# A change to a kernel

A Trainium2 kernel in Tile for eight cores. Each change is traced through the code before it is run; then its result is given, and at the end why.

## The inputs

From the reference program:

~~~python
D_MODEL = 1024
BATCH = 1
SEQ = 256
DEPTH = 2
HEAD_DIM = 64
BLK = 128
H_SB = 4
DIL_PATTERNS = ((128, 1), (512, 4), (2048, 16))
H_PER_DIL = 2
H_DIL = H_PER_DIL * len(DIL_PATTERNS)
H_SWA_Q = 6
H_SWA_KV = 2
SWA_WINDOW = 128
N_BUCKETS = 32
MAX_REL_DIST = 2048
N_SOFT_HEADS = H_DIL + H_SWA_Q
D_FF = 2816
RMS_EPS = 1e-6
ADA_CHUNKS = 9
IN_SPLITS = (H_SB * HEAD_DIM, H_SB * HEAD_DIM, H_SB * HEAD_DIM,
             H_DIL * HEAD_DIM, H_DIL * HEAD_DIM, H_DIL * HEAD_DIM,
             H_SWA_Q * HEAD_DIM, H_SWA_KV * HEAD_DIM, H_SWA_KV * HEAD_DIM,
             D_MODEL, D_MODEL, D_MODEL)
D_IN = sum(IN_SPLITS)
kernel_name = 'hybrid_sb_dilated_swa_macaron'
_drawn_inputs = setup_float32
def setup_float32(seed: int = 0) -> dict:
    key = jax.random.key(0)
    ks = jax.random.split(key, 18)
    f32 = jnp.float32
    nrm = lambda k, shape, scale: jax.random.normal(k, shape, f32) * scale
    return {
        'x': nrm(ks[0], (BATCH, SEQ, D_MODEL), 1.0),
        'c': nrm(ks[1], (BATCH, D_MODEL), 1.0),
        'w_ada': nrm(ks[2], (DEPTH, D_MODEL, ADA_CHUNKS * D_MODEL), 0.5 * D_MODEL ** -0.5),
        'b_ada': nrm(ks[3], (DEPTH, ADA_CHUNKS * D_MODEL), 0.02),
        'norm_gain': 1.0 + nrm(ks[4], (DEPTH, 3, D_MODEL), 0.05),
        'w_ffn_gate': nrm(ks[5], (DEPTH, 2, D_MODEL, D_FF), D_MODEL ** -0.5),
        'w_ffn_up': nrm(ks[6], (DEPTH, 2, D_MODEL, D_FF), D_MODEL ** -0.5),
        'w_ffn_down': nrm(ks[7], (DEPTH, 2, D_FF, D_MODEL), D_FF ** -0.5),
        'w_in': nrm(ks[8], (DEPTH, D_MODEL, D_IN), D_MODEL ** -0.5),
        'w_br_sb': nrm(ks[9], (DEPTH, H_SB * HEAD_DIM, D_MODEL), (H_SB * HEAD_DIM) ** -0.5),
        'w_br_dil': nrm(ks[10], (DEPTH, H_PER_DIL * HEAD_DIM, D_MODEL), (H_PER_DIL * HEAD_DIM) ** -0.5),
        'w_br_swa': nrm(ks[11], (DEPTH, H_SWA_Q * HEAD_DIM, D_MODEL), (H_SWA_Q * HEAD_DIM) ** -0.5),
        'w_out': nrm(ks[12], (DEPTH, D_MODEL, D_MODEL), D_MODEL ** -0.5),
        'sinks': nrm(ks[13], (DEPTH, H_SWA_Q), 0.5),
        'rel_bias': nrm(ks[14], (N_BUCKETS, N_SOFT_HEADS), 0.5),
        'final_gain': 1.0 + nrm(ks[15], (D_MODEL,), 0.05),
    }
def setup_float32(seed=0):
    import zlib
    import numpy as np
    out = dict(_drawn_inputs(seed))
    spreads = {}
    factors = {'norm_gain': 2.844, 'sinks': 8.0}
    for name, (base, spread) in spreads.items():
        noise = np.random.default_rng([zlib.crc32(name.encode()), seed]).standard_normal(out[name].shape)
        drawn = base * np.exp(spread * noise) if base else spread * noise
        out[name] = __import__('jax').numpy.asarray(drawn.astype(out[name].dtype))
    for name, factor in factors.items():
        out[name] = (out[name] * factor).astype(out[name].dtype)
    return out
def setup_inputs():
    return {k: jnp.asarray(v).astype(jnp.bfloat16) for k, v in setup_float32(0).items()}
~~~

## The kernel

This version passes the check below.

~~~python
import math
import numpy as np
import ml_dtypes
import concourse.bass as bass
from concourse import mybir
BF = mybir.dt.bfloat16
F32 = mybir.dt.float32
I32 = mybir.dt.int32
AF = mybir.ActivationFunctionType
OP = mybir.AluOpType
AX = mybir.AxisListType
G8 = [list(range(8))]
ALLC = ("core_a", "core_b", "hbm")
NEG = -1.0e9
EPS = 1e-6
ET = mybir.EngineType
ENGS = {ET.PE, ET.DVE, ET.Activation, ET.Pool, ET.SP}
FCH = (128, 128, 96)
XL = 1.8
NBANK = 6
DEP = mybir.DependencyInfo(mybir.DependencyClass.Sync, mybir.DependencyReason.DATA)
def input_shard_spec():
    return {
        "c": (None, ALLC),
        "w_ada": (None, ALLC, None),
        "w_ffn_gate": (None, None, None, ALLC),
        "w_ffn_up": (None, None, None, ALLC),
        "w_ffn_down": (None, None, ALLC, None),
    }
def _bucket(n):
    n = np.asarray(n)
    nf = np.maximum(n, 1).astype(np.float32)
    large = 16 + (np.log(nf / np.float32(16)) / np.float32(math.log(2048 / 16)) * np.float32(16)).astype(np.int32)
    return np.where(n < 16, n, np.minimum(large, 31))
def _constants():
    bf = ml_dtypes.bfloat16
    oh = np.zeros((8, 33, 4, 384), np.float32)
    flag = np.zeros((8, 128, 8), np.float32)
    for core in range(8):
        dil = core < 2
        for i in range(384):
            rel = 255 - i
            for u, g in enumerate((0, 2, 1)):
                if dil:
                    w, d = ((128, 1), (512, 4), (2048, 16))[g]
                    ok = rel >= 0 and rel % d == 0 and rel <= w
                else:
                    ok = g == 0 and 0 <= rel <= 127
                oh[core, int(_bucket(rel)) if ok else 32, u, i] = 1.0
            if rel < 1:
                oh[core, 32, 3, i] = 1.0
        flag[core, :, 0] = 0.0 if dil else -1.0e30
        flag[core, :, 1] = 1.0 if dil else 0.0
        flag[core, :, 2] = 0.0 if dil else 1.0
        flag[core, :, 3] = NEG if dil else 0.0
        flag[core, 0:64, 4] = 1.0
        flag[core, 64:128, 4] = -0.5
        flag[core, :, 5] = 0.125
        flag[core, :, 6] = 1.0
        flag[core, 0:64, 7] = 0.125
        flag[core, 64:128, 7] = 1.0
    idn = np.eye(128, dtype=np.float32)
    mats = np.stack([idn, idn[::-1]], axis=1).astype(bf)
    return oh.reshape(8, 33, 1536).astype(bf), flag, mats
def _rev(a):
    step, n = a.ap[-1]
    return bass.AP(tensor=a.tensor, offset=a.offset + (n - 1) * step, ap=[*[list(z) for z in a.ap[:-1]], [-step, n]])
def kernel(tc, ins, outs):
    nc = tc.nc
    oh_n, flag_n, mats_n = _constants()
    oh_d = nc.inline_tensor(oh_n, name="c_onehot")
    flag_d = nc.inline_tensor(flag_n, name="c_flag")
    mats_d = nc.inline_tensor(mats_n, name="c_mats")
    toep = nc.dram_tensor("toep", [1536], BF, kind="Internal")
    pid = nc.partition_id()
    sl = (pid + 6) % 8
    nt = sl // 6
    kv = sl // 3
    is7 = sl // 7
    f0 = pid * 128
    V = nc.vector
    S_ = nc.scalar
    flight, depth = [], [3]
    def load(out, in_):
        i = nc.sync.dma_start(out=out, in_=in_)
        if len(flight) >= depth[0]:
            tc.add_manual_dep(i.ins, flight[-depth[0]].ins.name, DEP, reason="pace")
        flight.append(i)
        return i
    def small(out, in_):
        nc.scalar.dma_start(out=out, in_=in_)
    with tc.sbuf_pool(name="w", bufs=1) as wp, tc.sbuf_pool(name="f", bufs=2) as fp, \
            tc.sbuf_pool(name="ad", bufs=2) as adp, tc.sbuf_pool(name="a", bufs=2) as ap, \
            tc.sbuf_pool(name="h", bufs=4) as hp, tc.psum_pool(name="ps", bufs=6) as pp, \
            tc.psum_pool(name="pb", bufs=1) as pbig, tc.manual_schedule(engines=ENGS):
        def bank(name, dt=F32):
            return pp.tile([128, 512 if dt == F32 else 1024], dt, tag="bank", name=name)
        def big(name):
            return pbig.tile([128, 1024], F32, tag="big", name=name)
        warm = wp.tile([1, 2], F32, name="warm")
        V.memset(warm[:], 0.0)
        S_.activation(warm[:, 1:2], warm[:, 0:1], AF.Tanh)
        cs = wp.tile([128, 1], BF, name="cs")
        load(cs[:], ins["c"].rearrange("o p -> p o"))
        ada = {0: adp.tile([128, 9216], BF, tag="ada", name="ada0")}
        def load_ada(l, a, b):
            for i in range(a, b):
                load(ada[l][:, i * 1024:(i + 1) * 1024], ins["w_ada"][l, :, i * 1024:(i + 1) * 1024])
        load_ada(0, 0, 2)
        mats = wp.tile([128, 2, 128], BF, name="mats")
        small(mats[:], mats_d[:])
        idn, anti = mats[:, 0, :], mats[:, 1, :]
        bad = wp.tile([72, 2, 128], BF, name="bad")
        small(bad[:], ins["b_ada"].rearrange("l (n p) -> n l p", p=128))
        gn = wp.tile([56, 128], BF, name="gn")
        small(gn[0:48, :], ins["norm_gain"].rearrange("l j (n p) -> (l j n) p", p=128))
        small(gn[48:56, :], ins["final_gain"].rearrange("(n p) -> n p", p=128))
        xo = wp.tile([128, 2, 128], BF, name="xo")
        small(xo[:], ins["x"][0].rearrange("(t p) n -> p t n", p=128)[:, :, bass.ds(f0, 128)])
        wg, wu, wd, win, wb, wo = {}, {}, {}, {}, {}, {}
        def load_gu(l, f):
            wg[l, f] = fp.tile([128, 8, 352], BF, tag="wg", name=f"wg{l}{f}")
            wu[l, f] = fp.tile([128, 8, 352], BF, tag="wu", name=f"wu{l}{f}")
            for w_, s_ in ((wg, "w_ffn_gate"), (wu, "w_ffn_up")):
                src = ins[s_][l, f].rearrange("(k p) n -> p k n", p=128)
                for a, b in ((0, 3), (3, 6), (6, 8)):
                    load(w_[l, f][:, a:b], src[:, a:b])
        def load_d(l, f):
            wd[l, f] = fp.tile([128, 3, 1024], BF, tag="wd", name=f"wd{l}{f}")
            for k in range(2):
                load(wd[l, f][:, k, :], ins["w_ffn_down"][l, f, 128 * k:128 * k + 128])
            load(wd[l, f][0:96, 2, :], ins["w_ffn_down"][l, f, 256:352])
        def load_attn(l):
            wi = ins["w_in"][l].rearrange("(k p) n -> p k n", p=128)
            w = win[l] = wp.tile([128, 8, 960], BF, name=f"win{l}")
            offs = [
                (0, sl * 64 + 1920 - nt * 1536), (64, sl * 64 + nt * 512),
                (128, kv * 64 + 2304 - nt * 1280 + is7 * 64), (192, sl * 64 + 256 + nt * 640),
                (256, pid * 64 + 1024), (320, pid * 64 + 1408),
                (384, kv * 64 + 2432 - nt * 1024 + is7 * 64), (448, sl * 64 + 512 + nt * 768), (512, pid * 64 + 1792),
            ]
            for d, o in offs:
                load(w[:, :, d:d + 64], wi[:, :, bass.ds(o, 64)])
            for b in range(3):
                for a in (0, 4):
                    load(w[:, a:a + 4, 576 + 128 * b:704 + 128 * b], wi[:, a:a + 4, bass.ds(f0 + 2560 + 1024 * b, 128)])
        def load_out(l):
            a = wb[l] = wp.tile([128, 8, 128], BF, name=f"wb{l}")
            cols = bass.ds(f0, 128)
            load(a[0:64, 0:2], ins["w_br_dil"][l].rearrange("(h d) n -> d h n", d=64)[:, :, cols])
            load(a[0:64, 2:8], ins["w_br_swa"][l].rearrange("(h d) n -> d h n", d=64)[:, :, cols])
            load(a[64:128, 2:6], ins["w_br_sb"][l].rearrange("(h d) n -> d h n", d=64)[:, :, cols])
            wo[l] = wp.tile([128, 8, 128], BF, name=f"wo{l}")
            for k in (0, 4):
                load(wo[l][:, k:k + 4], ins["w_out"][l].rearrange("(k p) n -> p k n", p=128)[:, k:k + 4, cols])
        load_gu(0, 0)
        load_d(0, 0)
        def attn_consts():
            fr = wp.tile([1, 1536], BF, name="fr")
            for g in range(4):
                pf = bank("pf")
                nc.tensor.matmul(pf[0:1, 0:384], rb[:, g:g + 1], oh[:, g * 384:(g + 1) * 384], start=True, stop=True)
                V.tensor_scalar(out=fr[:, g * 384:(g + 1) * 384], in0=pf[0:1, 0:384], scalar1=8.0, scalar2=None, op0=OP.mult)
            nc.gpsimd.dma_start(out=toep[:].unsqueeze(0), in_=fr[:])
            V.tensor_scalar(out=snf[:], in0=snk[:], scalar1=flag[:, 2:3], scalar2=flag[:, 3:4], op0=OP.mult, op1=OP.add)
            V.tensor_scalar(out=snf8[:], in0=snf[:], scalar1=8.0, scalar2=None, op0=OP.mult)
        ones_c = wp.tile([128, 1], BF, name="ones_c")
        V.memset(ones_c[:], 1.0)
        ones8 = wp.tile([8, 128], F32, name="ones8")
        V.memset(ones8[:], 1.0)
        halft = wp.tile([128, 256], F32, name="halft")
        V.memset(halft[:], 0.5)
        idf = wp.tile([128, 128], F32, name="idf")
        Fs = [wp.tile([128, 130], F32, name="F0"), wp.tile([128, 258], F32, name="F1")]
        for h in range(2):
            V.memset(Fs[h][:, 128 * (h + 1):128 * (h + 1) + 1], 1.0)
        csf = wp.tile([128, 4], F32, name="csf")
        sc = wp.tile([128, 2], BF, name="sc")
        S_.activation(csf[:, 0:1], cs[:], AF.Tanh, scale=0.5)
        V.tensor_scalar(out=csf[:, 1:2], in0=csf[:, 0:1], scalar1=0.5, scalar2=0.5, op0=OP.mult, op1=OP.add)
        V.tensor_tensor(out=csf[:, 2:3], in0=csf[:, 1:2], in1=cs[:], op=OP.mult)
        V.tensor_copy(out=sc[:, 0:1], in_=csf[:, 2:3])
        V.tensor_tensor(out=csf[:, 3:4], in0=csf[:, 2:3], in1=sc[:, 0:1], op=OP.subtract)
        V.tensor_copy(out=sc[:, 1:2], in_=csf[:, 3:4])
        flag = wp.tile([128, 8], F32, name="flag")
        rb = wp.tile([33, 4], BF, name="rb")
        oh = wp.tile([33, 1536], BF, name="oh")
        snk = wp.tile([128, 2], BF, name="snk")
        snf = wp.tile([128, 2], F32, name="snf")
        snf8 = wp.tile([128, 2], F32, name="snf8")
        Bt = wp.tile([128, 4, 256], BF, name="Bt")
        small(flag[:], flag_d[bass.ds(pid, 1)].rearrange("o p f -> (o p) f"))
        small(oh[:], oh_d[bass.ds(pid, 1)].rearrange("o p f -> (o p) f"))
        V.memset(rb[:], 0.0)
        V.memset(rb[32:33, :], NEG)
        for g, ho in enumerate(((sl + 6) % 12, pid + 4, pid + 2)):
            small(rb[0:32, g:g + 1], ins["rel_bias"][:, bass.ds(ho, 1)])
        for l in range(2):
            small(snk[:, l:l + 1], ins["sinks"][l:l + 1, bass.ds(sl % 6, 1)].broadcast_to([128, 1]))
        modf = wp.tile([128, 2, 72], F32, name="modf")
        mown = wp.tile([128, 2, 9], F32, name="mown")
        badT = wp.tile([128, 144], F32, name="badT")
        def mod_send(l, a, b):
            n = b - a
            pm = bank("pm")
            for i, c in enumerate(range(a, b)):
                nc.tensor.matmul(pm[:, 2 * i:2 * i + 2], ada[l][:, c * 128:(c + 1) * 128], sc[:], start=True, stop=True)
            ms = wp.tile([128, n], F32, name=f"ms{l}{a}")
            V.tensor_reduce(ms[:], pm[:, 0:2 * n].rearrange("p (f two) -> p f two", two=2), axis=AX.X, op=OP.add)
            mr = wp.tile([128, 8, n], F32, name=f"mr{l}{a}")
            with tc.collective(replica_groups=G8, shared_outs=[mr[:]], sems=1, stream="M") as cc:
                inc = cc.remote_dma_broadcast_einops(mr[:], ms[:], remote_sem=cc.sems[0], repeat="R p f -> S p R f")
                cc.wait_inc(cc.sems[0], inc, acquire=[mr[:]])
            return mr
        def mod_recv(mr, l, a, b):
            n = b - a
            ma = wp.tile([128, n], F32, name=f"ma{l}{a}")
            V.tensor_reduce(ma[:], mr[:].rearrange("p r f -> p f r"), axis=AX.X, op=OP.add)
            V.tensor_tensor(out=modf[:, l, a:b], in0=ma[:], in1=badT[:, l * 72 + a:l * 72 + b], op=OP.add)
            v = modf[:, l, a:b].rearrange("p (c r) -> p c r", r=8)
            V.tensor_copy(out=mown[:, l, a // 8:b // 8].unsqueeze(2), in_=v[:, :, bass.ds(pid, 1)])
        mr0 = mod_send(0, 0, 16)
        pb = bank("pb", BF)
        for l in range(2):
            nc.tensor.transpose(pb[:, l * 72:(l + 1) * 72], bad[:, l, :], idn[0:72, 0:72])
        nc.tensor.transpose(pb[:, 144:200], gn[:], idn[0:56, 0:56])
        V.tensor_copy(out=badT[:], in_=pb[:, 0:144])
        gown = wp.tile([128, 7], F32, name="gown")
        gall = wp.tile([128, 7, 8], F32, name="gall")
        V.tensor_copy(out=gall[:], in_=pb[:, 144:200].rearrange("p (a r) -> p a r", r=8))
        V.tensor_scalar(out=gown[:].unsqueeze(2), in0=gall[:, :, bass.ds(pid, 1)], scalar1=2.0, scalar2=None, op0=OP.mult)
        V.tensor_copy(out=idf[:], in_=idn)
        px = bank("px", BF)
        xs = []
        for h in range(2):
            nc.tensor.transpose(px[:, h * 128:(h + 1) * 128], xo[:, h, :], idn)
        for h in range(2):
            x0 = hp.tile([128, 128], F32, name="xT")
            V.tensor_copy(out=x0[:], in_=px[:, h * 128:(h + 1) * 128])
            xs.append(x0)
        s1 = wp.tile([128, 6], F32, name="s1")
        m2h = wp.tile([128, 6], F32, name="m2h")
        half = wp.tile([128, 3], F32, name="half")
        V.memset(half[:], 0.25)
        V.memset(half[:, 1:2], 0.5)
        def mod_own(l, a, b):
            mv = mown[:, l].rearrange("p (j t) -> p j t", t=3)
            j0, j1 = (a // 8 + 1) // 3, (b // 8 + 1) // 3
            i = slice(l * 3 + j0, l * 3 + j1)
            if j1 > j0:
                V.scalar_tensor_tensor(out=s1[:, i].unsqueeze(2), in0=mv[:, j0:j1, 1:2], scalar=1.0, in1=gown[:, i].unsqueeze(2), op0=OP.add, op1=OP.mult)
            j0, j1 = a // 24, b // 24
            i = slice(l * 3 + j0, l * 3 + j1)
            if j1 > j0:
                V.tensor_tensor(out=m2h[:, i].unsqueeze(2), in0=mv[:, j0:j1, 2:3], in1=half[:, j0:j1].unsqueeze(2), op=OP.mult)
        mod_recv(mr0, 0, 0, 16)
        mod_own(0, 0, 16)
        def st(ops, after="", out="", lat=0.0, get=0, put=0, big=0):
            return (ops.split(), after.split(), out, lat, get, put, big)
        def gather(x, pay, name, bufs, h):
            sq = hp.tile([128, 128], BF, name="sq")
            S_.activation(sq[:], x[:], AF.Square)
            W = pay.shape[-1]
            H = hp.tile([128, 8, W], BF, name=name, bufs=bufs)
            with tc.collective(replica_groups=G8, shared_outs=[H[:]], sems=1, stream=f"h{h}") as cc:
                inc = cc.remote_dma_broadcast_einops(H[:], pay[:], remote_sem=cc.sems[0], repeat="R p f -> S p R f")
                cc.wait_inc(cc.sems[0], inc, acquire=[H[:]])
            yield st("P.07 A.2", "x", "ss", lat=1.4, get=1, put=1)
            pq = bank("pq")
            nc.tensor.matmul(pq[0:1, 0:128], ones_c[:], sq[:], start=True, stop=True)
            sr = hp.tile([1, 128], F32, name="sr")
            S_.activation(sr[:], pq[0:1, 0:128], AF.Copy, bias=128 * EPS)
            ss = hp.tile([8, 128], F32, name="ss")
            with tc.collective(replica_groups=G8, shared_outs=[ss[:]], sems=1, stream=f"s{h}") as cc:
                inc = cc.remote_dma_broadcast_einops(ss[:], sr[:], remote_sem=cc.sems[0], repeat="R p f -> S (R p) f")
                cc.wait_inc(cc.sems[0], inc, acquire=[ss[:]])
            return H, ss
        def m0_col(l, jj):
            pay = hp.tile([128, 130], BF, name="pay")
            V.tensor_copy(out=pay[:, 128:130], in_=mown[:, l, 3 * jj:3 * jj + 1].broadcast_to([128, 2]))
            return pay
        def gather_h(x, pay, l, jj, h):
            i = l * 3 + jj
            V.tensor_scalar(out=pay[:, 0:128], in0=x[:], scalar1=s1[:, i:i + 1], scalar2=None, op0=OP.mult)
            return (yield from gather(x, pay, "H", 3, h))
        def col_scale(ss):
            yield st("P.1", "ss", "pc", get=1)
            pc = bank("pc")
            nc.tensor.matmul(pc[:, 0:1], ss[:], ones8[:, 0:1], start=True, stop=True)
            yield st("V.95", "pc", "rc", put=1)
            z = pc[:, 0:1]
            y = hp.tile([128, 5], F32, name="rc")
            V.tensor_scalar(out=y[:, 0:1].bitcast(I32), in0=z.bitcast(I32), scalar1=-0.5, scalar2=float(0x5F3759DF), op0=OP.mult, op1=OP.add)
            V.scalar_tensor_tensor(out=y[:, 1:2], in0=z, scalar=y[:, 0:1], in1=y[:, 0:1], op0=OP.mult, op1=OP.mult)
            V.scalar_tensor_tensor(out=y[:, 2:3], in0=y[:, 1:2], scalar=3.0, in1=y[:, 0:1], op0=OP.subtract, op1=OP.mult)
            V.scalar_tensor_tensor(out=y[:, 3:4], in0=z, scalar=y[:, 2:3], in1=y[:, 2:3], op0=OP.mult, op1=OP.mult)
            V.scalar_tensor_tensor(out=y[:, 4:5], in0=y[:, 3:4], scalar=12.0, in1=y[:, 2:3], op0=OP.subtract, op1=OP.mult)
            y = y[:, 4:5]
            return y
        def row_scale(y):
            yield st("P.25 A.16", "rc", "rs", get=1, put=1)
            pr = bank("pr")
            nc.tensor.matmul(pr[:, 0:128], y.broadcast_to([128, 128]), idf[:], start=True, stop=True)
            rs = hp.tile([128, 128], F32, name="rs")
            S_.copy(rs[:], pr[:, 0:128])
            return rs
        def residual(pz, x, i, nxt):
            pay = m0_col(*nxt) if nxt else None
            yield st("V.6 A.2", "pz", "x", put=1)
            xn = hp.tile([128, 128], F32, name="xT")
            V.scalar_tensor_tensor(out=xn[:], in0=pz[:, 0:128], scalar=m2h[:, i:i + 1], in1=x[:], op0=OP.mult, op1=OP.add)
            return xn, pay
        def bc3(rs, n, parts=128):
            return rs[0:parts].unsqueeze(1).broadcast_to([parts, n, 128])
        shared = {}
        def ffn(x, H, ss, l, f, jj, h, nxt):
            i = l * 3 + jj
            act = ap.tile([128, 3, 128], BF, name="act")
            nn = 129 if h == 0 else 128
            pgs, ts = [], {}
            def gates(c):
                n = FCH[c]
                yield st("P1.2", "H", f"g{c}", get=1)
                pg = bank("pg")
                for e, w_ in enumerate((wg[l, f], wu[l, f])):
                    for k in range(8):
                        nc.tensor.matmul(pg[0:n, 256 * e:256 * e + nn], w_[:, k, c * 128:c * 128 + n], H[:, k, 0:nn], start=(k == 0 and e == 0), stop=(k == 7 and e == 1))
                pgs.append(pg)
            def ev1(c):
                yield st("V.46 A.62" if h else "V.6 A.62", f"g{c} rs", f"e{c}", put=1)
                n, pg = FCH[c], pgs[c]
                pv = pg[0:n].rearrange("p (e f) -> p e f", e=2)
                if h == 0:
                    bc = ap.tile([128, 3], F32, name=f"bc{c}")
                    V.tensor_copy(out=bc[0:n, 0:2].unsqueeze(2), in_=pv[:, :, 128:129])
                    V.tensor_scalar(out=bc[0:n, 2:3], in0=pg[0:n, 128:129], scalar1=0.5, scalar2=None, op0=OP.mult)
                    shared[l, f, c] = bc
                bc = shared[l, f, c]
                t12 = ap.tile([128, 2, 128], F32, name="t12", bufs=3)
                V.tensor_tensor(out=t12[0:n], in0=pv[:, :, 0:128], in1=bc3(rs, 2, n), op=OP.mult)
                tb = ap.tile([128, 128], F32, name="t1b", bufs=3)
                S_.activation(tb[0:n], t12[0:n, 0], AF.Identity, bias=bc[0:n, 0:1])
                th = ap.tile([128, 128], F32, name="thf", bufs=3)
                S_.activation(th[0:n], t12[0:n, 0], AF.Tanh, bias=bc[0:n, 2:3], scale=0.5)
                ts[c] = t12, tb, th, bc
            def ev2(c):
                yield st("V.5", f"e{c}", f"a{c}")
                n = FCH[c]
                t12, tb, th, bc = ts[c]
                yy = ap.tile([128, 128], F32, name="yy")
                V.scalar_tensor_tensor(out=yy[0:n], in0=t12[0:n, 1], scalar=bc[0:n, 1:2], in1=tb[0:n], op0=OP.add, op1=OP.mult)
                V.scalar_tensor_tensor(out=act[0:n, c, :], in0=th[0:n], scalar=1.0, in1=yy[0:n], op0=OP.add, op1=OP.mult)
            pd = []
            def down(c):
                yield st("P.6", f"a{c}", f"d{c}", get=2 if c == 0 else 0)
                n = FCH[c]
                if c == 0:
                    pd.extend([bank("pda"), bank("pdb")])
                for m in range(8):
                    nc.tensor.matmul(pd[m // 4][:, m % 4 * 128:(m % 4 + 1) * 128], wd[l, f][0:n, c, m * 128:(m + 1) * 128], act[0:n, c, :], start=(c == 0 and m % 4 == 0), stop=(c == 2 and m % 4 == 3))
            yield from gates(0)
            rc = yield from col_scale(ss)
            rs = yield from row_scale(rc)
            yield from gates(1)
            yield from ev1(0)
            yield from gates(2)
            yield from ev1(1)
            yield from ev2(0)
            yield from down(0)
            yield from ev1(2)
            yield from ev2(1)
            yield from down(1)
            yield from ev2(2)
            yield from down(2)
            yield st("A.6", "d2", "D0", put=1)
            D = ap.tile([128, 8, 128], BF, name="D")
            S_.copy(D[:, 0:4].rearrange("p a b -> p (a b)"), pd[0][:])
            yield st("V.6", "d2", "D", lat=XL, put=1)
            V.tensor_copy(out=D[:, 4:8].rearrange("p a b -> p (a b)"), in_=pd[1][:])
            Rv = ap.tile([128, 8, 128], BF, name="Rv")
            with tc.collective(replica_groups=G8, shared_outs=[Rv[:]], sems=1, stream=f"h{h}") as cc:
                inc = cc.remote_dma_broadcast_einops(Rv[:], D[:], remote_sem=cc.sems[0], rearrange="R p S f -> S p R f")
                cc.wait_inc(cc.sems[0], inc, acquire=[Rv[:]])
            yield st("P.55", "D", "pz", get=1)
            pz = bank("pz")
            for r in range(8):
                nc.tensor.matmul(pz[:, 0:128], idn, Rv[:, r, :], start=(r == 0), stop=(r == 7))
            return (yield from residual(pz, x, i, nxt))
        m0b = wp.tile([128, 2, 8], BF, name="m0b")
        def v_bias(l):
            p = bank("pvb")
            for k in range(8):
                nc.tensor.matmul(p[:, 0:192], m0b[:, l, k:k + 1].broadcast_to([128, 128]), win[l][:, k, 384:576], start=(k == 0), stop=(k == 7))
            bv = wp.tile([128, 192], F32, name=f"bv{l}")
            S_.copy(bv[:], p[:, 0:192])
            return bv
        def attn(x, H, ss, l, h, nxt):
            w = win[l]
            nn = 129 if h == 0 else 128
            nk = h + 1
            wd_ = 128 * nk
            if h == 0:
                shared["K", l], shared["K2", l], shared["V", l] = [], [], []
            Ks, K2s, Vs = shared["K", l], shared["K2", l], shared["V", l]
            yield st("P.6", "H", "q2", get=1)
            pq = bank("pqk")
            pqv = pq[:, 0:387].rearrange("p (b f) -> p b f", f=129)
            def qk_mm(bs):
                for b in bs:
                    for k in range(8):
                        nc.tensor.matmul(pq[:, 129 * b:129 * b + nn], w[:, k, 128 * b:128 * b + 128], H[:, k, 0:nn], start=(k == 0 and b == 2), stop=(k == 7 and b == 1))
            qk_mm((2,))
            yield st("P1.2", "H", "q01")
            qk_mm((0, 1))
            rc = yield from col_scale(ss)
            rs = yield from row_scale(rc)
            yield st("V.5", "rs q01", "k2q")
            if h == 0:
                bq = ap.tile([128, 3], F32, name="bq")
                V.tensor_copy(out=bq[:].unsqueeze(2), in_=pqv[:, :, 128:129])
                shared["bq", l] = bq
            bq = shared["bq", l]
            qk = ap.tile([128, 3, 128], F32, name="qkf")
            qkb = hp.tile([128, 3, 128], BF, name="qkb")
            V.tensor_tensor(out=qk[:, 2], in0=pqv[:, 2, 0:128], in1=rs[:], op=OP.mult)
            V.tensor_scalar(out=qkb[:, 2], in0=qk[:, 2], scalar1=bq[:, 2:3], scalar2=None, op0=OP.add)
            V.tensor_tensor(out=qk[:, 0:2], in0=pqv[:, 0:2, 0:128], in1=bc3(rs, 2), op=OP.mult)
            yield st("A.35", "k2q", "qkA", put=1)
            S_.activation(qkb[:, 0], qk[:, 0], AF.Identity, bias=bq[:, 0:1])
            V.tensor_scalar(out=qkb[:, 1], in0=qk[:, 1], scalar1=bq[:, 1:2], scalar2=None, op0=OP.add)
            if h == 0:
                yield st("P.8 A.2", "H", "bv", get=1, put=1)
                shared["bv", l] = v_bias(l)
            bv = shared["bv", l]
            yield st("P.8", "H", "pv", get=1)
            pv = bank("pv")
            for k in range(8):
                nc.tensor.matmul(pv[:, 0:192], H[:, k, 0:128], w[:, k, 384:576], start=(k == 0), stop=(k == 7))
            yield st("P.06 A.2", "k2q", "k2", get=1, put=1)
            pk = bank("pk")
            nc.tensor.matmul(pk[0:64, 0:128], idn[:, 64:128], qkb[:, 2, :], start=True, stop=True)
            k2 = hp.tile([64, 128], BF, name="k2")
            S_.copy(k2[:], pk[0:64, 0:128])
            Ks.append(qkb)
            K2s.append(k2)
            yield st("P.6", "k2 qkA", "S", big=1)
            Sb = big("S")
            Sv = Sb[:].rearrange("p (g f) -> p g f", g=4)
            for e in range(2):
                nc.tensor.matmul(Sv[:, 2 * e:2 * e + 2, 0:wd_], anti, Bt[:, 2 * e:2 * e + 2, 256 - wd_:256], start=True, stop=False)
            for g, lo in ((2, 64), (3, 64), (0, 0), (1, 0)):
                for c in range(nk):
                    lh = qkb[lo:lo + 64, 0, :] if g != 1 else qkb[0:64, 2, :]
                    rh = Ks[c][lo:lo + 64, 1, :] if g != 1 else K2s[c][:]
                    nc.tensor.matmul(Sv[:, g, 128 * c:128 * c + 128], lh, rh, start=False, stop=(c == nk - 1 and g in (1, 3)))
            yield st("V.9" if h else "V.5", "S", "mx")
            mx = ap.tile([128, 4], F32, name="mx")
            V.tensor_reduce(mx[:, 0:1], Sv[:, 0:3, 0:wd_], axis=AX.XY, op=OP.max)
            V.tensor_scalar(out=mx[:, 1:2], in0=mx[:, 0:1], scalar1=snf8[:, l:l + 1], scalar2=-0.125, op0=OP.max, op1=OP.mult)
            u = ap.tile([128, 256], F32, name="u")
            S_.activation(u[:, 0:wd_], Sv[:, 3, 0:wd_], AF.Tanh, scale=-0.0625)
            yield st("A.95" if h else "A.7", "mx", "ex", big=-1)
            P = ap.tile([128, 4, 256], BF, name="P")
            den = ap.tile([128, 4], F32, name="den")
            S_.activation(P[:, 0:3, 0:wd_], Sv[:, 0:3, 0:wd_], AF.Exp, bias=mx[:, 1:2], scale=0.125, accum_out=den[:, 0:1])
            S_.activation(den[:, 1:2], snf[:, l:l + 1], AF.Exp, bias=mx[:, 1:2])
            yield st("V.26", "pv", "V", put=1)
            Vt = hp.tile([128, 192], BF, name="Vt")
            V.scalar_tensor_tensor(out=Vt[:], in0=pv[:, 0:192], scalar=rc, in1=bv[:], op0=OP.mult, op1=OP.add)
            Vs.append(Vt)
            yield st("V1.0" if h else "V.6", "mx", "sb")
            V.tensor_scalar(out=u[:, 0:wd_], in0=u[:, 0:wd_], scalar1=1.0, scalar2=None, op0=OP.add)
            F = Fs[h]
            V.tensor_tensor_scan(_rev(F[:, 0:wd_]), _rev(u[:, 0:wd_]), halft[:, 0:wd_], 1.0, OP.mult, OP.mult)
            V.scalar_tensor_tensor(out=P[:, 3, 0:wd_], in0=u[:, 0:wd_], scalar=2.0, in1=F[:, 1:wd_ + 1], op0=OP.subtract, op1=OP.mult)
            yield st("V.45", "ex", "dg")
            V.tensor_tensor(out=den[:, 2:3], in0=den[:, 0:1], in1=den[:, 1:2], op=OP.add)
            V.reciprocal(den[:, 3:4], den[:, 2:3])
            dg = ap.tile([128, 128], BF, name="dg")
            V.tensor_scalar(out=dg[:], in0=idn, scalar1=den[:, 3:4], scalar2=None, op0=OP.mult)
            yield st("P1.8", "H", "pgt", get=1)
            pgt = bank("pgt")
            for b in range(3):
                for k in range(8):
                    nc.tensor.matmul(pgt[:, 129 * b:129 * b + nn], w[:, k, 576 + 128 * b:704 + 128 * b], H[:, k, 0:nn], start=(k == 0 and b == 0), stop=(k == 7 and b == 2))
            pgv = pgt[:, 0:387].rearrange("p (b f) -> p b f", f=129)
            yield st("P.25", "sb dg", "ptb", get=1)
            pts = [None, bank("ptb")]
            def trans(gs):
                for g in gs:
                    for c in range(nk):
                        o = ((g % 2) * nk + c) * 128
                        nc.tensor.matmul(pts[g // 2][:, o:o + 128], P[:, g, c * 128:(c + 1) * 128], idn if g == 3 else dg[:], start=True, stop=True)
            PT = ap.tile([128, 4, 2, 128], BF, name="PT")
            trans((3, 2))
            yield st("A.5" if h else "A.3", "ptb", "PTb", put=1)
            S_.copy(PT[:, 2:4, 0:nk, :], pts[1][:, 0:256 * nk].rearrange("p (g c f) -> p g c f", g=2, c=nk))
            yield st("P.25", "dg", "pta", get=1)
            pts[0] = bank("pta")
            trans((0, 1))
            yield st("V.6" if h else "V.35", "pta", "PTa", put=1)
            V.tensor_copy(out=PT[:, 0:2, 0:nk, :], in_=pts[0][:, 0:256 * nk].rearrange("p (g c f) -> p g c f", g=2, c=nk))
            yield st("P.5" if h else "P.3", "PTa PTb V", "po", get=1)
            po = bank("po")
            for c in range(nk):
                nc.tensor.matmul(po[64:128, 0:128], Vs[c][:, 64:128], PT[:, 3, c, :], start=(c == 0), stop=(c == nk - 1))
            for g, vs in ((2, 1), (0, 0), (1, 2)):
                for c in range(nk):
                    nc.tensor.matmul(po[0:64, 0:128], Vs[c][:, 64 * vs:64 * vs + 64], PT[:, g, c, :], start=(g == 2 and c == 0), stop=(g == 1 and c == nk - 1))
            yield st("A.2", "po", "oT", lat=XL, put=1)
            oT = ap.tile([128, 128], BF, name="oT")
            S_.activation(oT[:], po[:, 0:128], AF.Copy, scale=flag[:, 4:5])
            O = ap.tile([128, 8, 128], BF, name="O")
            with tc.collective(replica_groups=G8, shared_outs=[O[:]], sems=1, stream=f"h{h}") as cc:
                inc = cc.remote_dma_broadcast_einops(O[:], oT[:], remote_sem=cc.sems[0], repeat="R p f -> S p R f")
                cc.wait_inc(cc.sems[0], inc, acquire=[O[:]])
            yield st("V.55 A.9", "pgt rs", "tg", put=1)
            if h == 0:
                gb = ap.tile([128, 3], F32, name="gb")
                V.tensor_scalar(out=gb[:].unsqueeze(2), in0=pgv[:, :, 128:129], scalar1=0.5, scalar2=None, op0=OP.mult)
                shared["gb", l] = gb
            gb = shared["gb", l]
            tg = ap.tile([128, 3, 128], F32, name="tg")
            V.tensor_tensor(out=tg[:], in0=pgv[:, :, 0:128], in1=bc3(rs, 3), op=OP.mult)
            for b in range(3):
                S_.activation(tg[:, b, :], tg[:, b, :], AF.Tanh, bias=gb[:, b:b + 1], scale=0.5)
            yield st("P.9", "oT", "br", get=2)
            A = wb[l]
            pbr = bank("pbr")
            pbs = bank("pbs")
            for r in range(2, 6):
                nc.tensor.matmul(pbs[:, 0:128], A[64:128, r, :], O[64:128, r, :], start=(r == 2), stop=(r == 5))
            for b, rr in ((0, (0, 1)), (1, (2, 3, 4, 5, 6, 7))):
                for r in rr:
                    nc.tensor.matmul(pbr[:, b * 128:(b + 1) * 128], A[0:64, r, :], O[0:64, r, :], start=(r == 0), stop=(r == 7))
            yield st("V1.1", "br tg", "mg", lat=XL, put=2)
            prod = ap.tile([128, 3, 128], F32, name="prod")
            V.scalar_tensor_tensor(out=prod[:, 0], in0=tg[:, 0], scalar=1.0, in1=pbs[:, 0:128], op0=OP.add, op1=OP.mult)
            V.scalar_tensor_tensor(out=prod[:, 1:3].rearrange("p b f -> p (b f)"), in0=tg[:, 1:3].rearrange("p b f -> p (b f)"), scalar=1.0, in1=pbr[:, 0:256], op0=OP.add, op1=OP.mult)
            mg = ap.tile([128, 128], BF, name="mg")
            V.tensor_tensor(out=prod[:, 0, :], in0=prod[:, 0, :], in1=prod[:, 1, :], op=OP.add)
            V.tensor_tensor(out=mg[:], in0=prod[:, 0, :], in1=prod[:, 2, :], op=OP.add)
            M = ap.tile([128, 8, 128], BF, name="M")
            with tc.collective(replica_groups=G8, shared_outs=[M[:]], sems=1, stream=f"h{h}") as cc:
                inc = cc.remote_dma_broadcast_einops(M[:], mg[:], remote_sem=cc.sems[0], repeat="R p f -> S p R f")
                cc.wait_inc(cc.sems[0], inc, acquire=[M[:]])
            yield st("P.55", "mg", "pz", get=1)
            pz = bank("pz")
            for k in range(8):
                nc.tensor.matmul(pz[:, 0:128], wo[l][:, k, :], M[:, k, :], start=(k == 0), stop=(k == 7))
            return (yield from residual(pz, x, l * 3 + 1, nxt))
        def final(x, h):
            y = hp.tile([128, 128], BF, name="y")
            V.tensor_scalar(out=y[:], in0=x[:], scalar1=gown[:, 6:7], scalar2=None, op0=OP.mult)
            yield st("P.1 V.2", "x", "yt", get=1, put=1)
            py = bank("py", BF)
            nc.tensor.transpose(py[:, 0:128], y[:], idn)
            yt = hp.tile([128, 128], BF, name="yt")
            V.tensor_copy(out=yt[:], in_=py[:, 0:128])
            Y, ss = yield from gather(x, yt, "Y", 2, h)
            rc = yield from col_scale(ss)
            yield st("V.7", "rc", "out")
            ot = hp.tile([128, 8, 128], BF, name="ot", bufs=2)
            V.tensor_scalar(out=ot[:, 0:4], in0=Y[:, 0:4], scalar1=rc, scalar2=None, op0=OP.mult)
            S_.activation(ot[:, 4:8], Y[:, 4:8], AF.Copy, scale=rc)
            nc.sync.dma_start(out=outs[0][0, h * 128:(h + 1) * 128, :], in_=ot[:].rearrange("p r f -> p (r f)"))
        mrs = {}
        def send(l, a, b):
            yield st(f"P{(b - a) * 0.027:.2f} V.2", "", f"M{l}{a}", lat=XL, get=1, put=1)
            mrs[l, a] = mod_send(l, a, b)
        def recv(l, a, b):
            yield st("V.5" if b - a < 30 else "V1.2", f"M{l}{a}", f"mod{l}{a}")
            mod_recv(mrs[l, a], l, a, b)
            mod_own(l, a, b)
            if a <= 24 < b:
                V.tensor_copy(out=m0b[:, l, :], in_=modf[:, l, 24:32])
        def net(h):
            x = xs[h]
            pay = m0_col(0, 0)
            yield st("V.3 A.2", "", "x")
            H, ss = yield from gather_h(x, pay, 0, 0, h)
            for l in range(2):
                x, pay = yield from ffn(x, H, ss, l, 0, 0, h, (l, 1))
                H, ss = yield from gather_h(x, pay, l, 1, h)
                x, pay = yield from attn(x, H, ss, l, h, (l, 2))
                H, ss = yield from gather_h(x, pay, l, 2, h)
                x, pay = yield from ffn(x, H, ss, l, 1, 2, h, (1, 0) if l == 0 else None)
                if l == 0:
                    H, ss = yield from gather_h(x, pay, 1, 0, h)
            yield from final(x, h)
        def consts():
            yield st("P.8 V1.5", "", "con", get=1, put=1)
            attn_consts()
        def table():
            nc.gpsimd.dma_start(out=Bt[:], in_=bass.AP(tensor=toep, offset=0, ap=[[1, 128], [384, 4], [1, 256]]))
            yield from ()
        def last_third():
            yield from send(0, 48, 72)
        def weights(l, f):
            load_gu(l, f)
            load_d(l, f)
            if f == 0:
                load_attn(1)
                load_out(1)
            yield from ()
        beside = {
            (0, 0, "pc"): consts,
            (0, 0, "d0"): lambda: send(0, 16, 48),
            (0, 0, "D0"): table,
            (0, 0, "pz"): lambda: recv(0, 16, 48),
            (1, 0, "pz"): lambda: weights(1, 0),
            (0, 1, "ptb"): last_third,
            (0, 1, "pz"): lambda: recv(0, 48, 72),
            (1, 1, "pz"): lambda: send(1, 0, 72),
            (0, 2, "pz"): lambda: recv(1, 0, 72),
            (1, 2, "pz"): lambda: weights(1, 1),
        }
        def placed(h):
            stage = -1
            for d in net(h):
                if (h, stage, d[2]) in beside:
                    yield from beside[h, stage, d[2]]()
                stage += d[2] == "x"
                yield d
        load_ada(0, 2, 6)
        load_attn(0)
        load_out(0)
        load_ada(0, 6, 9)
        load_gu(0, 1)
        load_d(0, 1)
        ada[1] = adp.tile([128, 9216], BF, tag="ada", name="ada1")
        load_ada(1, 0, 9)
        live, bigs, now = 0, 0, 0.0
        done = [{}, {}]
        free = {"P": 0.0, "V": 0.0, "A": 0.0}
        gens = [placed(0), placed(1)]
        nxt = [next(g) for g in gens]
        cnt = [{}, {}]
        while any(nxt):
            best = None
            for h in range(2):
                if nxt[h] is None:
                    continue
                ops, after, out, lat, get, put, bg = nxt[h]
                if live + get > NBANK or (bg > 0 and bigs):
                    continue
                if h == 1 and out[0] != "M" and cnt[0].get(out, 0) <= cnt[1].get(out, 0):
                    continue
                t0 = max([free[ops[0][0]]] + [done[h].get(a, done[1 - h].get(a, 0.0) if a[0] == "M" else 0.0) for a in after])
                key = (t0, h)
                if best is None or key < best[0]:
                    best = (key, h)
            assert best is not None, (nxt, live, bigs)
            (t0, _), h = best
            ops, after, out, lat, get, put, bg = nxt[h]
            live += get - put
            bigs += bg
            t = t0
            for o in ops:
                t = max(t, free[o[0]]) + float(o[1:])
                free[o[0]] = t
                t += 0.15
            done[h][out] = t + lat
            if out == "x":
                done[h]["H"] = t + XL
            nxt[h] = next(gens[h], None)
            cnt[h][out] = cnt[h].get(out, 0) + 1
~~~

## The check

Each version is built for the chip and then run in the instruction-level simulator with its race detector on. The run must end, and the outputs must be finite and agree with the reference within bounds. A version can fail by a data race, a semaphore race, a deadlock, NaN or inf, wrong values, a read of memory that it has not written, or a refusal by the build. The simulator fills memory that was never written with NaN and refuses most reads of bytes that still belong to an earlier tile. Tile gives a tile its slot at its first write; tiles of one tag take their slots in the order in which the code first writes them, while other ready work may be reordered; a deadlock over slots is found when the kernel is built. The race detector takes semaphore waits and drains, with what follows from them, as order. Queue order serves between TensorE's matmuls and transposes, except in the row-tile case below; on another engine it does not order a compute instruction's write after an earlier compute instruction's read, whatever the distance. It also counts as data races, when nothing orders them, two engines on one PSUM bank and 32-partition quadrant, reads included; two matmuls from different row tiles of one tiling mode into one bank and quadrant; and two Pool instructions in which different Q7 cores both read or both write the same 16 partitions, the cores being counted from each operand's start partition. A wait on an engine's compute instruction covers its earlier compute instructions. Most reads of SBUF or PSUM bytes last written under another tensor's name are refused, padding included.

## Change 1, to the kernel above

~~~diff
--- before.py
+++ after.py
@@ -155,13 +155,12 @@
                 load(wo[l][:, k:k + 4], ins["w_out"][l].rearrange("(k p) n -> p k n", p=128)[:, k:k + 4, cols])
         load_gu(0, 0)
         load_d(0, 0)
+        fr = wp.tile([1, 1536], BF, name="fr")
         def attn_consts():
-            fr = wp.tile([1, 1536], BF, name="fr")
             for g in range(4):
                 pf = bank("pf")
                 nc.tensor.matmul(pf[0:1, 0:384], rb[:, g:g + 1], oh[:, g * 384:(g + 1) * 384], start=True, stop=True)
                 V.tensor_scalar(out=fr[:, g * 384:(g + 1) * 384], in0=pf[0:1, 0:384], scalar1=8.0, scalar2=None, op0=OP.mult)
-            nc.gpsimd.dma_start(out=toep[:].unsqueeze(0), in_=fr[:])
             V.tensor_scalar(out=snf[:], in0=snk[:], scalar1=flag[:, 2:3], scalar2=flag[:, 3:4], op0=OP.mult, op1=OP.add)
             V.tensor_scalar(out=snf8[:], in0=snf[:], scalar1=8.0, scalar2=None, op0=OP.mult)
         ones_c = wp.tile([128, 1], BF, name="ones_c")
@@ -260,35 +259,30 @@
         def gather(x, pay, name, bufs, h):
             sq = hp.tile([128, 128], BF, name="sq")
             S_.activation(sq[:], x[:], AF.Square)
+            yield st("P.07 V.07", "x", "H", lat=XL, get=1, put=1)
             W = pay.shape[-1]
+            pq = bank("pq")
+            nc.tensor.matmul(pq[:, 0:1], sq[:], ones_c[:], start=True, stop=True)
+            V.tensor_scalar(out=pay[:, W - 2:W].bitcast(F32), in0=pq[:, 0:1], scalar1=128 * EPS, scalar2=None, op0=OP.add)
             H = hp.tile([128, 8, W], BF, name=name, bufs=bufs)
             with tc.collective(replica_groups=G8, shared_outs=[H[:]], sems=1, stream=f"h{h}") as cc:
                 inc = cc.remote_dma_broadcast_einops(H[:], pay[:], remote_sem=cc.sems[0], repeat="R p f -> S p R f")
                 cc.wait_inc(cc.sems[0], inc, acquire=[H[:]])
-            yield st("P.07 A.2", "x", "ss", lat=1.4, get=1, put=1)
-            pq = bank("pq")
-            nc.tensor.matmul(pq[0:1, 0:128], ones_c[:], sq[:], start=True, stop=True)
-            sr = hp.tile([1, 128], F32, name="sr")
-            S_.activation(sr[:], pq[0:1, 0:128], AF.Copy, bias=128 * EPS)
-            ss = hp.tile([8, 128], F32, name="ss")
-            with tc.collective(replica_groups=G8, shared_outs=[ss[:]], sems=1, stream=f"s{h}") as cc:
-                inc = cc.remote_dma_broadcast_einops(ss[:], sr[:], remote_sem=cc.sems[0], repeat="R p f -> S (R p) f")
-                cc.wait_inc(cc.sems[0], inc, acquire=[ss[:]])
-            return H, ss
+            return H
         def m0_col(l, jj):
-            pay = hp.tile([128, 130], BF, name="pay")
+            pay = hp.tile([128, 132], BF, name="pay")
             V.tensor_copy(out=pay[:, 128:130], in_=mown[:, l, 3 * jj:3 * jj + 1].broadcast_to([128, 2]))
             return pay
         def gather_h(x, pay, l, jj, h):
             i = l * 3 + jj
             V.tensor_scalar(out=pay[:, 0:128], in0=x[:], scalar1=s1[:, i:i + 1], scalar2=None, op0=OP.mult)
             return (yield from gather(x, pay, "H", 3, h))
-        def col_scale(ss):
-            yield st("P.1", "ss", "pc", get=1)
-            pc = bank("pc")
-            nc.tensor.matmul(pc[:, 0:1], ss[:], ones8[:, 0:1], start=True, stop=True)
-            yield st("V.95", "pc", "rc", put=1)
-            z = pc[:, 0:1]
+        def col_scale(H):
+            yield st("V1.1", "H", "rc")
+            z = hp.tile([128, 1], F32, name="z")
+            W = H.shape[-1]
+            V.tensor_reduce(z[:], H[:, :, W - 2:W].bitcast(F32).rearrange("p r o -> p (r o)"), axis=AX.X, op=OP.add)
+            z = z[:]
             y = hp.tile([128, 5], F32, name="rc")
             V.tensor_scalar(out=y[:, 0:1].bitcast(I32), in0=z.bitcast(I32), scalar1=-0.5, scalar2=float(0x5F3759DF), op0=OP.mult, op1=OP.add)
             V.scalar_tensor_tensor(out=y[:, 1:2], in0=z, scalar=y[:, 0:1], in1=y[:, 0:1], op0=OP.mult, op1=OP.mult)
@@ -313,7 +307,7 @@
         def bc3(rs, n, parts=128):
             return rs[0:parts].unsqueeze(1).broadcast_to([parts, n, 128])
         shared = {}
-        def ffn(x, H, ss, l, f, jj, h, nxt):
+        def ffn(x, H, l, f, jj, h, nxt):
             i = l * 3 + jj
             act = ap.tile([128, 3, 128], BF, name="act")
             nn = 129 if h == 0 else 128
@@ -358,8 +352,8 @@
                     pd.extend([bank("pda"), bank("pdb")])
                 for m in range(8):
                     nc.tensor.matmul(pd[m // 4][:, m % 4 * 128:(m % 4 + 1) * 128], wd[l, f][0:n, c, m * 128:(m + 1) * 128], act[0:n, c, :], start=(c == 0 and m % 4 == 0), stop=(c == 2 and m % 4 == 3))
+            rc = yield from col_scale(H)
             yield from gates(0)
-            rc = yield from col_scale(ss)
             rs = yield from row_scale(rc)
             yield from gates(1)
             yield from ev1(0)
@@ -394,7 +388,7 @@
             bv = wp.tile([128, 192], F32, name=f"bv{l}")
             S_.copy(bv[:], p[:, 0:192])
             return bv
-        def attn(x, H, ss, l, h, nxt):
+        def attn(x, H, l, h, nxt):
             w = win[l]
             nn = 129 if h == 0 else 128
             nk = h + 1
@@ -402,6 +396,7 @@
             if h == 0:
                 shared["K", l], shared["K2", l], shared["V", l] = [], [], []
             Ks, K2s, Vs = shared["K", l], shared["K2", l], shared["V", l]
+            rc = yield from col_scale(H)
             yield st("P.6", "H", "q2", get=1)
             pq = bank("pqk")
             pqv = pq[:, 0:387].rearrange("p (b f) -> p b f", f=129)
@@ -412,7 +407,6 @@
             qk_mm((2,))
             yield st("P1.2", "H", "q01")
             qk_mm((0, 1))
-            rc = yield from col_scale(ss)
             rs = yield from row_scale(rc)
             yield st("V.5", "rs q01", "k2q")
             if h == 0:
@@ -555,14 +549,14 @@
             yield st("P.1 V.2", "x", "yt", get=1, put=1)
             py = bank("py", BF)
             nc.tensor.transpose(py[:, 0:128], y[:], idn)
-            yt = hp.tile([128, 128], BF, name="yt")
-            V.tensor_copy(out=yt[:], in_=py[:, 0:128])
-            Y, ss = yield from gather(x, yt, "Y", 2, h)
-            rc = yield from col_scale(ss)
+            yt = hp.tile([128, 130], BF, name="yt")
+            V.tensor_copy(out=yt[:, 0:128], in_=py[:, 0:128])
+            Y = yield from gather(x, yt, "Y", 2, h)
+            rc = yield from col_scale(Y)
             yield st("V.7", "rc", "out")
             ot = hp.tile([128, 8, 128], BF, name="ot", bufs=2)
-            V.tensor_scalar(out=ot[:, 0:4], in0=Y[:, 0:4], scalar1=rc, scalar2=None, op0=OP.mult)
-            S_.activation(ot[:, 4:8], Y[:, 4:8], AF.Copy, scale=rc)
+            V.tensor_scalar(out=ot[:, 0:4], in0=Y[:, 0:4, 0:128], scalar1=rc, scalar2=None, op0=OP.mult)
+            S_.activation(ot[:, 4:8], Y[:, 4:8, 0:128], AF.Copy, scale=rc)
             nc.sync.dma_start(out=outs[0][0, h * 128:(h + 1) * 128, :], in_=ot[:].rearrange("p r f -> p (r f)"))
         mrs = {}
         def send(l, a, b):
@@ -578,19 +572,22 @@
             x = xs[h]
             pay = m0_col(0, 0)
             yield st("V.3 A.2", "", "x")
-            H, ss = yield from gather_h(x, pay, 0, 0, h)
+            H = yield from gather_h(x, pay, 0, 0, h)
             for l in range(2):
-                x, pay = yield from ffn(x, H, ss, l, 0, 0, h, (l, 1))
-                H, ss = yield from gather_h(x, pay, l, 1, h)
-                x, pay = yield from attn(x, H, ss, l, h, (l, 2))
-                H, ss = yield from gather_h(x, pay, l, 2, h)
-                x, pay = yield from ffn(x, H, ss, l, 1, 2, h, (1, 0) if l == 0 else None)
+                x, pay = yield from ffn(x, H, l, 0, 0, h, (l, 1))
+                H = yield from gather_h(x, pay, l, 1, h)
+                x, pay = yield from attn(x, H, l, h, (l, 2))
+                H = yield from gather_h(x, pay, l, 2, h)
+                x, pay = yield from ffn(x, H, l, 1, 2, h, (1, 0) if l == 0 else None)
                 if l == 0:
-                    H, ss = yield from gather_h(x, pay, 1, 0, h)
+                    H = yield from gather_h(x, pay, 1, 0, h)
             yield from final(x, h)
         def consts():
             yield st("P.8 V1.5", "", "con", get=1, put=1)
             attn_consts()
+        def toep_store():
+            nc.gpsimd.dma_start(out=toep[:].unsqueeze(0), in_=fr[:])
+            yield from ()
         def table():
             nc.gpsimd.dma_start(out=Bt[:], in_=bass.AP(tensor=toep, offset=0, ap=[[1, 128], [384, 4], [1, 256]]))
             yield from ()
@@ -604,7 +601,8 @@
                 load_out(1)
             yield from ()
         beside = {
-            (0, 0, "pc"): consts,
+            (0, 0, "rc"): consts,
+            (0, 0, "rs"): toep_store,
             (0, 0, "d0"): lambda: send(0, 16, 48),
             (0, 0, "D0"): table,
             (0, 0, "pz"): lambda: recv(0, 16, 48),
@@ -661,7 +659,5 @@
                 free[o[0]] = t
                 t += 0.15
             done[h][out] = t + lat
-            if out == "x":
-                done[h]["H"] = t + XL
             nxt[h] = next(gens[h], None)
             cnt[h][out] = cnt[h].get(out, 0) + 1
~~~

### Trace

1. The diff, in order.
   - `fr` moves out of `attn_consts`, and the `toep` store leaves that function.
   - `gather`: the square sum becomes `pq[:, 0:1]`. It goes as fp32 into the last two bf16 columns of `pay`, and the `sr`/`ss` broadcast on streams `s0`/`s1` disappears.
   - `m0_col`: `pay` grows from 130 to 132 columns.
   - `col_scale` reduces those columns of `H` on VectorE, with no PSUM bank.
   - `ffn` and `attn` run `col_scale` first and lose `ss`.
   - `final`: `yt` grows to 130 columns, and `Y` is sliced `0:128`.
   - `beside`: `consts` is keyed on `rc`, the new `toep_store` on `rs`.
   - The list scheduler takes `H` from a stage, no longer from `x`.

2. `fr`, tag of its own in `wp` with one buffer. The `tile()` call writes nothing. The first writers are the four `V.tensor_scalar(out=fr[:, g * 384:...]`, which cover 0:384 up to 1152:1536. Does the store see all of them? The first `x` stage makes stage 0; `consts` runs before the yield of `rc`, and `toep_store` before the yield of `rs`, which `row_scale(rc)` issues later. So the store is traced after all 1536 writes to the tile it reads.

3. Does the `Bt` read still follow the store? In stage 0 the order is `rc`, `rs`, `d0`, then `D0`, where `table` reads `toep`. Its last element is 127 + 3·384 + 255 = 1534, below 1536. The Trainium skill says that two DMAs on one queue are not ordered by it. The order rests on a dependency over the same `toep` handle, with writer traced before reader; the diff alters neither handle nor pattern. No call takes the `toep` bytes before `D0`.

4. The new matmul: `matmul(pq[:, 0:1], sq[:], ones_c[:])`. The stationary operand is [128 features, 128 tokens] and the moving one [128, 1], so partition t of the output is token t's sum over this core's 128 features. Both operands are bf16 and the output is fp32 in one bank: legal. The old route gave the sums as a row on partition 0; a later transpose-like matmul with `ones8` put them on partitions. Both end with token on partition.

5. Payload layout. With W = 132, columns 0:128 come from `gather_h`, 128:130 from `m0_col`, and 130:132 from `pay[:, W - 2:W].bitcast(F32)`. Is any column unwritten or overwritten? The three ranges tile 0:132. Byte offset 260 and row pitch 264 are multiples of 4, so the fp32 access is aligned. For `yt`, W = 130: 0:128 from `tensor_copy`, 128:130 the sum, at byte 256 with pitch 260. Nothing is missing there either.

6. Readers of `H`: `H[:, k, 0:nn]` with nn = 129 or 128 reaches column 128, the m0 column, and never 130. `Y[:, 0:4, 0:128]` and `Y[:, 4:8, 0:128]` skip the sum. So raw fp32 halves enter no bf16 arithmetic.

7. Could a low half that looks like a bf16 NaN matter? Roughly one in 256 low halves has an all-ones exponent. The only instruction that handles it as bf16 is the broadcast, with equal dtypes on both sides, `H` and `pay`, hence a copy without a cast. The consumer views the pair as fp32. A simulator test of finiteness on a DMA's bf16 view is not visible in these lines and stays a residual risk.

8. `col_scale`: `H[:, :, 130:132].bitcast(F32)` is [128, 8, 1], with r step 66 fp32 elements (65 for `Y`), both whole. `rearrange("p r o -> p (r o)")` merges a dimension of size 1, leaving step 66, count 8: one expressible step. Whether the builder accepts a merge over a unit dimension is not printed. The sum is Σ over 8 cores of (ss_r + 128·EPS) = ss + 1024·EPS, as before. `z` is SBUF fp32, and `z.bitcast(I32)` feeds the same iteration. All its operands start at partition 0, so no quadrants differ.

9. Is the scale also right against `gown` doubled and the two Newton steps? Those lines are untouched and z has the same value up to fp32 summation order. Values hold.

10. PSUM banks. Stage `H` has get=1, put=1; its bank is written by TensorE and read by `V.tensor_scalar` in the same stage. `col_scale` takes none where it took one. In `ffn`, `gates(0)` now follows `rc`, and `row_scale` has get=1, put=1. In `attn`, q2 holds a bank while `rs` takes one and returns it. Pressure is no higher than before, and `live + get > NBANK` still guards the six slots. `consts` cycles four `pf` tiles one after another, each with its evacuation traced before the next matmul, so one slot suffices.

11. Waits removed with the `ss` block: only those for `ss`. The `H` wait, `cc.wait_inc(..., acquire=[H[:]])`, stands, and now covers the sum too. The sum is written into `pay` before the collective is traced, on every trip: first (h=0, l=0), middle (l=1 attention), and last (`final`, through `yt`).

12. Slots of `H` (3), `pay` (4), `z` (4). Could a fourth `H` wait on a reader traced later? The h=1 rule keeps the second half from leading, and the earliest-start choice keeps the first half near it. The usual order 0,1,0,1 gives the fourth `H` the slot of the first half-1... corrected: slot 0, last held by the first half-0 `H`, whose `gates`, `rc` and other reads precede its next `x`. `z` is read only inside its own stage. No cycle appears.

13. VectorE now waits for a collective in `rc`. Could cores block each other? Every core traces the same order, and each send depends only on earlier traced work, the `H` matmul included. `cnt` for `H` advances once per gather in each half, so h=1 is not starved; keys `(0, 0, "rc")` and `(0, 0, "rs")` each occur once. `done[h]["H"]` is set at t + XL by its own stage, a modelled time from which the list scheduler chooses the next stage.

14. Weighing: no ordering, layout, slot or value fault was found. The riskiest new access is the fp32 view of `H` columns 130:132. It is closed by the write `pay[:, W - 2:W].bitcast(F32)` ahead of the collective and by the acquire on `H`. What remains is the builder's handling of the unit-dimension merge, and a possible finiteness test on the copy. A pass is expected.

Verdict before the run: it passes the check (chance of passing: 77 in 100).

### Result

The version produced NaN or inf.

~~~text
concourse.bass_interp.WorkerFailure: Worker process crashed during simulation: 1 (exit code 1)
Worker 1 raised bass_rust.NonfiniteError: pay_297 has 1 nan elements, 0.005918560606060606%
~~~

## Trying a fix

Step 7 found it. In pay_297 one nan in 0.00592% means 16896 = 128·132 elements read as bf16: a low half in column 130. The repair tried is to broadcast only finite bf16 values; a rounded sum plus its remainder does this, for `yt` too, without another collective.

~~~diff
--- before.py
+++ after.py
@@ -264,5 +264,6 @@
             pq = bank("pq")
             nc.tensor.matmul(pq[:, 0:1], sq[:], ones_c[:], start=True, stop=True)
-            V.tensor_scalar(out=pay[:, W - 2:W].bitcast(F32), in0=pq[:, 0:1], scalar1=128 * EPS, scalar2=None, op0=OP.add)
+            V.tensor_scalar(out=pay[:, W - 2:W - 1], in0=pq[:, 0:1], scalar1=128 * EPS, scalar2=None, op0=OP.add)
+            V.scalar_tensor_tensor(out=pay[:, W - 1:W], in0=pq[:, 0:1], scalar=128 * EPS, in1=pay[:, W - 2:W - 1], op0=OP.add, op1=OP.subtract)
             H = hp.tile([128, 8, W], BF, name=name, bufs=bufs)
             with tc.collective(replica_groups=G8, shared_outs=[H[:]], sems=1, stream=f"h{h}") as cc:
@@ -282,5 +283,5 @@
             z = hp.tile([128, 1], F32, name="z")
             W = H.shape[-1]
-            V.tensor_reduce(z[:], H[:, :, W - 2:W].bitcast(F32).rearrange("p r o -> p (r o)"), axis=AX.X, op=OP.add)
+            V.tensor_reduce(z[:], H[:, :, W - 2:W], axis=AX.XY, op=OP.add)
             z = z[:]
             y = hp.tile([128, 5], F32, name="rc")
~~~

Both columns now hold finite numbers: the sum rounded to bf16, and the remainder computed from the same PSUM column. The fp32 reduction over 8·2 values restores the sum to about 17 bits, well below the bf16 rounding elsewhere. The `XY` form already serves `mx`. New risks are the mixed dtypes in `scalar_tensor_tensor` and a fault that the early stop hid; both look small. Chance of passing: 88 in 100.

The patched version passed the check.

The run confirms that two finite bf16 columns per sum pass the check; it was not run on a chip. The patch removes the pattern that the test refuses and adds no wait on another core, though its second VectorE instruction reads the column that the first has just written and must be ordered after it. It gives up the exact fp32 sum and costs one more VectorE instruction per gather, which the stage's `V.07` does not model. Column 130 rests on the low half lying first; the message names no column. The two hunks were tested only together.

## Why change 1 failed

The finiteness test goes by the tile's dtype in the broadcast's view, here BF for `pay[:]`. A raw fp32 low half is arbitrary mantissa bits, a NaN when bits 14 to 7 are all ones and bits 6 to 0 are not all zero. Before the change the F32 tiles `sr` and `ss` protected the sums. Only the checker objects to this: the broadcast calls for no cast, and `col_scale` reads the bytes as fp32. So nothing shown says that the unpatched version would give wrong values on a chip; the patch meets the check's test.

The trace in hindsight. Step 7 reached the place, gave about one in 256, and left the finiteness test as "a residual risk". It weighed the pass as if the test met only values consumed as numbers, though the check lists NaN or inf as a failure beside wrong values, and the step itself had named the broadcast as handling the halves as bf16.

It also never multiplied its own rate out. Each half makes six `pay` gathers and one `yt` gather, 14 payloads in all. At 128 sums each that is 1792 low halves per core, so about seven patterns with an all-ones exponent are expected if the bits are taken as random. Such a pattern was near certain; only the test that meets it was open.

Step 14 then called the fp32 view closed by the write and the acquire. Those settle order and say nothing of the bit patterns.

Step 8's open question about merging the unit dimension was settled by the run: the failing version reached simulation with the merge in place. The patched `col_scale` has no such merge.

To carry over. When a change packs fp32 words into a bf16 tile through a bitcast, check whether any instruction or DMA reads those words through a bf16 view, since the simulator tests most operand reads, the broadcast's of `pay` among them, in the dtype of their view. Multiply the one-in-256 chance of an all-ones exponent in a low half by the number of words written.
